# Forward pass of RWKV, feed-forward, SGU, attention and PEER expert layers

A Trainium2 kernel in raw Bass, and a series of changes to it. Each change is traced through the code, then its result is given.

The program runs six stages, from `rwkv` to `peer`, over 512 rows of 1024 values held in `X`. Python first records the calls for each engine in a `Queue`; `flush` later emits them with semaphore waits, where a `Tok` stands for one increment of a queue's own semaphore and a `Landed` for 16 on a DMA's semaphore. `S`, `V` and `G` are chained, so each entry also waits for the queue's preceding compute entry. Buffers and PSUM banks rotate through `Turns`, and a place's `free` holds the tokens that its next user waits for. In `peer`, 96 early expert units are interleaved with the top-k work by `between`, write their results to `Ad`, and are closed off by `fence` before their memory is used again.

## The inputs

The reference program's inputs, by name, type and shape:

~~~text
x: float32 [1, 512, 1024]
norm_gains: float32 [2, 4, 1024]
rwkv_mix: float32 [1, 6, 1024]
rwkv_w_rkv: float32 [1, 3, 1024, 1024]
rwkv_w0: float32 [1, 1024]
rwkv_w1: float32 [1, 1024, 64]
rwkv_w2: float32 [1, 64, 1024]
rwkv_a0: float32 [1, 1024]
rwkv_a1: float32 [1, 1024, 64]
rwkv_a2: float32 [1, 64, 1024]
rwkv_g1: float32 [1, 1024, 160]
rwkv_g2: float32 [1, 160, 1024]
rwkv_k_k: float32 [1, 1024]
rwkv_k_a: float32 [1, 1024]
rwkv_r_k: float32 [1, 16, 64]
rwkv_gn_w: float32 [1, 1024]
rwkv_gn_b: float32 [1, 1024]
rwkv_w_o: float32 [1, 1024, 1024]
sgu_w_in: float32 [1, 1024, 2048]
sgu_b_in: float32 [1, 2048]
sgu_ln_w: float32 [1, 1024]
sgu_ln_b: float32 [1, 1024]
sgu_ws: float32 [1, 8, 128, 128]
sgu_bs: float32 [1, 8, 128]
sgu_w_out: float32 [1, 1024, 1024]
ffn_w_gate: float32 [2, 1024, 2816]
ffn_w_up: float32 [2, 1024, 2816]
ffn_w_down: float32 [2, 2816, 1024]
c_2: float32 [1, 1024]
ada_w_2: float32 [1, 1024, 6144]
ada_b_2: float32 [1, 6144]
norm1_g_2: float32 [1, 1024]
w_in_2: float32 [1, 1024, 2240]
mla_q_lat_g_2: float32 [1, 384]
mla_w_q_up_2: float32 [1, 384, 768]
mla_kv_lat_g_2: float32 [1, 256]
mla_w_kv_up_2: float32 [1, 256, 1024]
mla_q_g_2: float32 [1, 192]
mla_k_g_2: float32 [1, 192]
diff_q_g_2: float32 [1, 64]
diff_k_g_2: float32 [1, 64]
diff_lq1_2: float32 [1, 64]
diff_lk1_2: float32 [1, 64]
diff_lq2_2: float32 [1, 64]
diff_lk2_2: float32 [1, 64]
diff_subln_g_2: float32 [1, 128]
w_out_2: float32 [1, 1024, 1024]
norm2_g_2: float32 [1, 1024]
peer_w_q_2: float32 [1, 1024, 2048]
peer_sub_keys_2: float32 [1, 8, 2, 128, 128]
peer_u_2: float32 [1, 16384, 1024]
peer_v_2: float32 [1, 16384, 1024]
~~~

## The kernel

This version passes the check below. Parts that the changes do not touch are left out, as marked.

~~~python
from contextlib import ExitStack
import numpy as np
import concourse.bass as bass
from concourse import mybir
F32 = mybir.dt.float32
R32 = mybir.dt.float32r
U8 = mybir.dt.uint8
U32 = mybir.dt.uint32
BF16 = mybir.dt.bfloat16
ALU = mybir.AluOpType
ACT = mybir.ActivationFunctionType
AX = mybir.AxisListType
T = 512
D = 1024
NT = T // 128
KD = D // 128
BASE = 16512
KB = 1024
AT_X, AT_RAW, AT_SPLIT, AT_PHASE, AT_CONST = 0, 16, 32, 56, 194
AHEAD = 2
NEARLY = 96
E_HALF = float(np.exp(-0.5))
LEVELS = (1, 2, 4, 8, 16, 32, 64)
VEC1 = (("ng00", 8), ("ng02", 8), ("ng10", 8), ("ng12", 8), ("mix", 48), ("w0", 8), ("a0", 8), ("kk", 8),
        ("ka", 8), ("rk", 8))
VEC2 = (("bin", 8), ("adab", 48), ("n1", 8), ("n2", 8), ("qlat", 3), ("kvlat", 2), ("qg", 1), ("kg", 1),
        ("subln", 1), ("c", 8))
class Tok:
    def __init__(self, queue, at):
        self.queue, self.at = queue, at
class Landed:
    def __init__(self, sem, value):
        self.sem, self.value = sem, value
class DmaSem:
    def __init__(self, sem):
        self.sem, self.value = sem, 0
def flat(w):
    if w is None:
        return []
    if isinstance(w, (Tok, Landed)):
        return [w]
    return [y for x in w for y in flat(x)]
class Queue:
    def __init__(self, sem, chained=False):
        self.sem, self.items, self.named, self.chained, self.done = sem, [], set(), chained, None
    def __call__(self, fn, *args, w=None, **kw):
        waits = flat(w)
        if self.chained and self.done is not None:
            waits.append(self.done)
        for t in waits:
            if isinstance(t, Tok):
                t.queue.named.add(t.at)
        before = self.done
        self.done = tok = Tok(self, len(self.items))
        self.items.append((fn, args, kw, waits, None))
        self.before = before
        return tok
    def dma(self, fn, out, in_, dsem, w=None):
        self(fn, out, in_, w=w)
        self.items[-1] = self.items[-1][:4] + (dsem.sem,)
        self.done = self.before
        dsem.value += 16
        return Landed(dsem.sem, dsem.value)
    def last(self):
        return self.done
    def count(self):
        self.rank, n = {}, 0
        for i in sorted(self.named):
            n += 1
            self.rank[i] = n
    def flush(self, eng):
        seen = {}
        for i, (fn, args, kw, waits, dsem) in enumerate(self.items):
            need = {}
            for t in waits:
                sem, value = (t.queue.sem, t.queue.rank[t.at]) if isinstance(t, Tok) else (t.sem, t.value)
                if need.get(id(sem), (sem, 0))[1] < value:
                    need[id(sem)] = (sem, value)
            for k, (sem, value) in need.items():
                if seen.get(k, 0) < value:
                    eng.wait_ge(sem, value)
                    seen[k] = value
            ins = fn(*args, **kw)
            if dsem is not None:
                ins.then_inc(dsem, 16)
            elif i in self.named:
                ins.then_inc(self.sem, 1)
class Place:
    def __init__(self, ap, dsem=None):
        self.ap, self.dsem, self.busy, self.last = ap, dsem, False, []
    @property
    def free(self):
        return self.last
    @free.setter
    def free(self, toks):
        self.last, self.busy = toks, False
class Turns:
    def __init__(self, places):
        self.places, self.n = places, 0
    def get(self):
        p = self.places[self.n % len(self.places)]
        self.n += 1
        assert not p.busy
        p.busy = True
        return p
def program(nc, I, out, ctx, first="rwkv", last="peer"):
    def sem(name):
        return ctx.enter_context(nc.semaphore(name))
    M, SP = Queue(sem("s_pe")), Queue(sem("s_sp"))
    S, V, G = (Queue(sem(n), chained=True) for n in ("s_act", "s_dve", "s_pool"))
    pe, act, dve, pool, sp = nc.tensor, nc.scalar, nc.vector, nc.gpsimd, nc.sync
    def place(name, kb, shape, dt=F32):
        return nc.alloc_sbuf_tensor_at(name, shape, dt, offset=BASE + kb * KB)
    X = place("x_rows", AT_X, [128, 4, D])[:, :, :]
    raws = Turns([Place(place(f"raw{i}", AT_RAW + 4 * i, [128, 1024])[:, :], DmaSem(sem(f"s_w{i}")))
                  for i in range(4)])
    splits = Turns([Place([place(f"w{n}{i}", AT_SPLIT + 8 * i + 4 * h, [128, 1024], R32)[:, :]
                           for h, n in enumerate("hl")]) for i in range(3)])
    views = {}
    def f(kb, cols):
        if (kb, cols) not in views:
            views[kb, cols] = place(f"f{kb}_{cols}", AT_PHASE + kb, [128, cols])
        return views[kb, cols][:, :]
    def fF(kb, k=8):
        return f(kb, k * 512).rearrange("p (k t) -> p k t", k=k)
    def fT(kb):
        return f(kb, 4 * D).rearrange("p (t d) -> p t d", t=4)
    def pair(name, kb, k):
        return [place(f"{name}_{n}", AT_PHASE + kb + 2 * k * h, [128, k, 512], R32)[:, :, :]
                for h, n in enumerate("hl")]
    psum = Turns([Place(ctx.enter_context(nc.psum_tensor(f"bank{i}", [128, 512], F32))[:, :]) for i in range(8)])
    at_c = [AT_CONST * KB]
    def sb(name, shape, dt=F32):
        size = int(np.prod(shape[1:])) * (1 if dt == U8 else 4)
        t = nc.alloc_sbuf_tensor_at(name, shape, dt, offset=BASE + at_c[0])
        at_c[0] += -(-size // 32) * 32
        return t
# ... lines 138 to 140 left out
    vec2 = sb("vec2", [128, 128])
    masks = sb("masks", [128, 10, 128], U8)
    gb0 = sb("gb0", [128, D])
    gb1 = sb("gb1", [128, D])
    small = sb("small", [128, 416])
    s_c = DmaSem(sem("s_c"))
    s_g0 = DmaSem(sem("s_g0"))
    s_g1 = DmaSem(sem("s_g1"))
    s_x = DmaSem(sem("s_x"))
    s_o = DmaSem(sem("s_o"))
    s_m = DmaSem(sem("s_m"))
    extra = f(0, 2048)
    raw = [extra[:, 0:128], extra[:, 128:256]]
# ... lines 154 to 174 left out
    for v, dst in enumerate((vec1, vec2)):
# ... lines 176 to 178 left out
        b.free = [vec_ready]
    vec_ready = V(dve.tensor_copy, masks[:, :, :].rearrange("p a b -> p (a b)"), extra[:, 256:1536], w=c_all)
    extra_free = vec_ready
    def vec(name, k):
        v, at = stacks[name]
        return (vec1, vec2)[v][:, at + k:at + k + 1]
    def bcol(dst, vector, dsem, w):
        return SP.dma(sp.dma_start, dst, vector.partition_broadcast(128), dsem, w=w)
    turn = [0]
    def evac(out_, in_, w, scale=None):
        turn[0] += 1
        if turn[0] % 2:
            if scale is None:
                return S(act.copy, out_, in_, w=w)
            return S(act.activation, out_, in_, ACT.Copy, scale=scale, w=w)
        if scale is None:
            return V(dve.tensor_copy, out_, in_, w=w)
        return V(dve.tensor_scalar, out_, in_, scale, None, ALU.mult, w=w)
# ... lines 197 to 199 left out
    def plan(W, rows, n0, n1, split=True):
        groups = []
        for g0 in range(n0, n1, 512):
            gw = min(512, n1 - g0)
            per, k, group = 1024 // gw, 0, []
            while k < len(rows):
                kn = 1
                while kn < per and k + kn < len(rows) and rows[k][1] == 128 and rows[k + kn][1] == 128:
                    kn += 1
                group.append(len(chunks))
                chunks.append((W, rows, k, kn, g0, gw, split))
                k += kn
            groups.append((g0, gw, group))
        plans.append((rows, groups, split))
    def fetch():
        W, rows, k, kn, g0, gw, split = chunks[len(staged)]
        slot = raws.get()
        r0, rn = rows[k]
        dst = slot.ap[0:rn, 0:kn * gw].rearrange("p (k n) -> p k n", k=kn)
        src = W[r0:r0 + kn * rn, g0:g0 + gw].rearrange("(k p) n -> p k n", k=kn)
        here = SP.dma(sp.dma_start, dst, src, slot.dsem, w=slot.free)
        if not split:
            staged.append((dst, None, here, slot))
            return
# ... lines 224 to 229 left out
    def chunk(i):
        while len(staged) < min(i + 1 + AHEAD, len(chunks)):
            fetch()
        return staged[i]
# ... lines 234 to 271 left out
    def two_parts(src, parts, k, w, eng=None):
        th = S(act.copy, parts[0][:, k, :], src, w=w)
        return [th, V(dve.tensor_tensor, parts[1][:, k, :], src, parts[0][:, k, :].bitcast(F32), ALU.subtract,
                      w=[w, th])]
    def rows_of(n):
        return [(r, min(128, n - r)) for r in range(0, n, 128)]
    def rstd(cols, n, eps, w, view=None):
        c = small[:, cols] if view is None else view
        t = V(dve.tensor_scalar, c, c, 1.0 / n, eps, ALU.mult, ALU.add, w=w)
        t = S(act.sqrt, c, c, w=t)
        return V(dve.reciprocal, c, c, w=t)
    def rms_rows(src, n, junk, at, w):
        for tt in range(NT):
            t = S(act.activation, junk, src(tt), ACT.Square, accum_out=small[:, at + tt:at + tt + 1],
                  w=[w(tt) if callable(w) else w, ])
        return rstd(slice(at, at + NT), n, 1e-6, t)
# ... lines 288 to 316 left out
    def norm_rows(x, tmp, w):
        r = rms_rows(lambda tt: x[:, tt, :], D, tmp[:, 0, :], 0, w)
        return [V(dve.tensor_scalar, tmp[:, tt, :], x[:, tt, :], small[:, tt:tt + 1], None, ALU.mult, w=r)
                for tt in range(NT)]
    def norm_fm(x, tmp, dst, gain, w, shift=None, temps=None):
        ts = norm_rows(x, tmp, w)
        take = split_take(dst, gain, shift, temps)
        got = to_fm(lambda tt, ft: tmp[:, tt, ft * 128:(ft + 1) * 128], KD, None, None, lambda tt: ts[tt], take)
        return [split_take.done[k] for k in range(KD)] if shift is not None else got
    gb = {"free0": None, "free1": None}
    def post_add(h, junk, h_done, gvec, x_w):
        gt = bcol(gb0[:, :], gvec, s_g0, gb["free0"])
        r = rms_rows(lambda tt: h[:, tt, :], D, junk, 0, h_done)
        ts = []
        for tt in range(NT):
            t = V(dve.scalar_tensor_tensor, h[:, tt, :], h[:, tt, :], small[:, tt:tt + 1], gb0[:, :],
                  ALU.mult, ALU.mult, w=[r, gt])
            ts.append(V(dve.tensor_tensor, X[:, tt, :], X[:, tt, :], h[:, tt, :], ALU.add, w=[t, x_w]))
        gb["free0"] = ts[-1]
        return ts
    def ffn_plan(i):
        for g0 in range(0, 2816, 512):
            for W in (I["ffn_w_gate"][i], I["ffn_w_up"][i]):
                plan(W, rows_of(D), g0, min(g0 + 512, 2816))
        plan(I["ffn_w_down"][i], rows_of(2816), 0, D)
# ... lines 342 to 352 left out
            def gate(j, m, b, t, g0=g0):
                j += g0 // 128
                at[j] = p = tmp.get()
                ready[j] = S(act.activation, p.ap, b, ACT.Silu, w=[t, p.free])
                return ready[j]
            def up(j, m, b, t, g0=g0):
                j += g0 // 128
                p = at[j]
                e = V(dve.tensor_tensor, p.ap, p.ap, b, ALU.mult, w=[t, ready[j]])
                ready[j] = p.free = two_parts(p.ap, a2, j, e)
                return e
# ... lines 364 to 368 left out
        def take(tt, n0, n, b, t):
            e = evac(o[:, tt, n0:n0 + n], b, [t, last])
            done[tt].append(e)
            return e
        gemm("T", lambda k: (a2[0][:, k, :], a2[1][:, k, :]), take, lambda k: ready[k])
        return post_add(o, f(0, D), lambda tt: [done[tt], M.last()], I["norm_gains"][i, 3], x_done)
    def rwkv_plan():
        W = I["rwkv_w_rkv"][0]
        plan(W[1], rows_of(D), 0, D)
        plan(W[0], rows_of(D), 0, D)
        for n, width in (("w", 64), ("a", 64)):
            plan(I[f"rwkv_{n}1"][0], rows_of(D), 0, width)
            plan(I[f"rwkv_{n}2"][0], rows_of(width), 0, D, split=False)
        plan(I["rwkv_g1"][0], rows_of(D), 0, 160)
        plan(W[2], rows_of(D), 0, D)
        plan(I["rwkv_g2"][0], rows_of(160), 0, D, split=False)
        plan(I["rwkv_w_o"][0], rows_of(D), 0, D)
    def rwkv(x_done):
# ... lines 387 to 402 left out
        def mixed(i):
            ts = []
            for k in range(KD):
                p = mt.get()
                e = V(dve.scalar_tensor_tensor, p.ap, xx[:, k, :], vec("mix", i * 8 + k), h[:, k, :],
                      ALU.mult, ALU.add, w=[xd[k], p.free])
                e = two_parts(p.ap, xs, k, [e, xs_free[k]])
                p.free = e
                ts.append(e)
            return ts
        def xs_of(k):
            return xs[0][:, k, :], xs[1][:, k, :]
        def to(dst, toks, w=None):
            def take(j, m, b, t):
                toks[j] = evac(dst[:, j, :], b, [t, w])
                return toks[j]
            return take
# ... lines 420 to 422 left out
        def project(i, take, kind="F"):
            ts = mixed(i)
            reads = gemm(kind, xs_of, take, lambda k: ts[k])
            for k in range(KD):
                xs_free[k] = [reads[k]]
# ... lines 428 to 430 left out
            def t1(tt, n0, n, b, t):
                got[tt] = S(act.copy, mid_rows[:, tt, :], b, w=[t, lof[0]])
                return got[tt]
# ... lines 434 to 443 left out
        def expand(width, md, take):
            rows = rows_of(width)
            gemm("F", lambda k: lo[k][0:rows[k][1], :], take, lambda k: md[k])
            lof[0] = [M.last()]
        pt_ = [f(132, 512), f(134, 512), f(136, 512)]
        sv = small[:, 128:160].rearrange("p (k c) -> p k c", k=8)
# ... lines 450 to 454 left out
        def keys(k):
            a = V(dve.tensor_scalar, ta[:, k, :], k_[:, k, :], vec("kk", k), None, ALU.mult, w=kt[k])
            c = S(act.activation, pt_[0], ta[:, k, :], ACT.Square, w=[a, tf[0]])
            b = psum.get()
            m = M(pe.matmul, b.ap, bones[:, :], pt_[0], start=True, stop=True, w=[c, b.free])
            c = S(act.sqrt, pt_[1], b.ap, w=m)
            b.free = [c]
            c = V(dve.tensor_scalar, pt_[1], pt_[1], 1e-12, None, ALU.max, w=c)
            c = V(dve.reciprocal, pt_[1], pt_[1], w=c)
            tf[0] = dn[k] = [m, V(dve.tensor_tensor, ta[:, k, :], ta[:, k, :], pt_[1], ALU.mult, w=c)]
        def decays(k):
# ... lines 466 to 469 left out
            c = V(dve.scalar_tensor_tensor, pt_[0], r_[:, k, :], vec("rk", k), k_[:, k, :], ALU.mult, ALU.mult,
                  w=[c, rt[k]])
            if not bonus_bank:
                bonus_bank.append(psum.get())
            b = bonus_bank[0]
# ... lines 475 to 490 left out
            c3 = S(act.activation, se[:, k, :], se[:, k, :], ACT.Exp, w=c2)
            c = V(dve.tensor_tensor, p4, p4, sv[:, k].unsqueeze(2).to_broadcast([128, 4, 128]),
                  ALU.subtract, w=[c1, c2])
            d = V(dve.tensor_tensor, lw[:, k, :], pt_[1], lw[:, k, :], ALU.subtract, w=c)
# ... lines 495 to 505 left out
        def fin_w(j, m, b, t):
            e = S(act.activation, lw[:, j, :], b, ACT.Sigmoid, bias=vec("w0", j), w=t)
            wt[j] = V(dve.tensor_scalar, lw[:, j, :], lw[:, j, :], -E_HALF, None, ALU.mult, w=e)
            return e
        def fin_a(j, m, b, t):
            at[j] = S(act.activation, aa[:, j, :], b, ACT.Sigmoid, bias=vec("a0", j), w=[t, x_read])
            return at[j]
# ... lines 513 to 521 left out
        def take_v(tt, n0, n, b, t):
            vt[(tt, n0)] = evac(v_[:, tt, n0:n0 + n], b, [t, [dn[k] for k in range(KD)]])
            return vt[(tt, n0)]
        project(2, take_v, "T")
        gg = h
        expand(160, md, to(gg, gt, [V.last()]))
        alld = [[dn[k] for k in range(KD)], [bt[k] for k in range(KD)], M.last()]
        sc_done = bonus_t = alld
        ra, ka, aa_, ba = r_, k_, ta, aa
        gw = bcol(gb0[:, :], I["rwkv_gn_w"][0], s_g0, M.last())
        gbias = bcol(gb1[:, :], I["rwkv_gn_b"][0], s_g1, M.last())
        bkT = [[f(16 + 8 * q, 1024), f(20 + 8 * q, 1024)] for q in range(2)]
        bk_free = [alld, alld]
        tr = {}
        def turn_bk(c):
            for src, dst, name in ((ba, bkT[c % 2][0], "b"), (ka, bkT[c % 2][1], "k")):
                for half in range(2):
                    b = psum.get()
                    for q in range(4):
                        t = M(pe.transpose, b.ap[:, q * 128:(q + 1) * 128],
                              src[:, half * 4 + q, c * 128:(c + 1) * 128], ident[:, :], w=[alld, b.free])
                    tr[name, c, half] = evac(dst[:, half * 512:(half + 1) * 512], b.ap, [t, bk_free[c % 2]])
                    b.free = [tr[name, c, half]]
        ST = f(128, 1024).rearrange("p (k v) -> p k v", k=8)
        Yc = f(132, 512)
        Sq = f(134, 512)
        names = ("AT", "AK", "RB", "RK", "X", "XT", "W")
        Tq = [{n: s[:, i * 512:(i + 1) * 512].rearrange("p (h x) -> p h x", h=4) for i, n in enumerate(names)}
              for s in (f(32, 4096), f(48, 4096))]
        Gs, U = f(46, 512), f(62, 512)
        z = [V(dve.memset, f(128, 1024), 0.0, w=alld)]
        for s in (32, 48):
            z.append(V(dve.memset, f(s, 4096)[:, 0:2048], 0.0, w=alld))
        def mk(i):
            return masks[:, i, :].unsqueeze(1).to_broadcast([128, 4, 128])
        STRICT, INCL, M1T = 7, 8, 9
        idb = ident[:, :].unsqueeze(1).to_broadcast([128, 4, 128])
        free = [None, None]
        gfree = ufree = ycf = None
        vend = []
        st_tok = {0: z[0], 1: z[0]}
        for ch in range(4):
            cs = slice(ch * 128, (ch + 1) * 128)
            turn_bk(ch)
            for gp in range(2):
                pairs = range(4 * gp, 4 * gp + 4)
                have = [{}, {}]
                for q in range(2):
                    B = Tq[q]
                    pr = slice(64 * q, 64 * q + 64)
                    for n, l_, r__, mask in (("AT", ba, aa_, STRICT), ("AK", ka, aa_, STRICT),
                                             ("RB", ba, ra, INCL), ("RK", ka, ra, INCL)):
                        b = psum.get()
                        for i, pf in enumerate(pairs):
                            t = M(pe.matmul, b.ap[:, i * 128:(i + 1) * 128], l_[pr, pf, cs], r__[pr, pf, cs],
                                  start=True, stop=True, w=[alld, b.free])
                        e = V(dve.copy_predicated, B[n], mk(mask), b.ap.rearrange("p (h x) -> p h x", h=4),
                              w=[t, z, free[q]])
                        b.free = [e]
                        have[q][n] = e
                    e = G(pool.tensor_copy, B["XT"], idb, w=[free[q], alld])
                    have[q]["XT"] = V(dve.copy_predicated, B["XT"], mk(M1T), B["AT"], w=[e, have[q]["AT"]])
                for q in range(2):
                    B = Tq[q]
# ... lines 586 to 591 left out
                for li in range(1, len(LEVELS)):
                    for q in range(2):
                        B = Tq[q]
# ... lines 595 to 600 left out
                    for q in range(2):
                        B = Tq[q]
                        b = psum.get()
                        for i in range(4):
                            t = M(pe.matmul, b.ap[:, i * 128:(i + 1) * 128], B["XT"][:, i, :], B["W"][:, i, :],
                                  start=True, stop=True, w=[have[q]["W"], have[q]["XT"], b.free])
                        have[q]["X"] = V(dve.copy_predicated, B["X"], mk(li),
                                         b.ap.rearrange("p (h x) -> p h x", h=4), w=t)
                        b.free = [have[q]["X"]]
                    for q in range(2):
                        B = Tq[q]
# ... lines 612 to 619 left out
                for i, pf in enumerate(pairs):
                    if ch:
                        M(pe.matmul, b.ap[:, i * 128:(i + 1) * 128], aa_[:, pf, cs], ST[:, pf, :], start=True,
                          stop=False, w=[st_tok[gp], b.free], skip_group_check=True)
                    for q in range(2):
                        hc = slice(pf * 128 + 64 * q, pf * 128 + 64 * q + 64)
                        t = M(pe.matmul, b.ap[:, i * 128 + 64 * q:i * 128 + 64 * q + 64], Tq[q]["AK"][:, i, :],
                              v_[:, ch, hc], start=not ch, stop=True, w=[have[q]["AK"], vw, b.free],
                              skip_group_check=True)
                e = S(act.copy, Gs, b.ap, w=[t, gfree])
# ... lines 630 to 640 left out
                for i, pf in enumerate(pairs):
                    if ch:
                        M(pe.matmul, b.ap[:, i * 128:(i + 1) * 128], ra[:, pf, cs], ST[:, pf, :], start=True,
                          stop=False, w=[st_tok[gp], b.free], skip_group_check=True)
                    for q in range(2):
                        o = slice(i * 128 + 64 * q, i * 128 + 64 * q + 64)
                        hc = slice(pf * 128 + 64 * q, pf * 128 + 64 * q + 64)
                        M(pe.matmul, b.ap[:, o], Tq[q]["RB"][:, i, :], U[:, o], start=not ch, stop=False,
                          w=[have[q]["RB"], ue, b.free], skip_group_check=True)
                        yt = M(pe.matmul, b.ap[:, o], Tq[q]["RK"][:, i, :], v_[:, ch, hc], start=False, stop=True,
                               w=[have[q]["RK"]], skip_group_check=True)
                yb = b
                free = [yt, yt]
                if ch < 3:
                    b = psum.get()
                    for i, pf in enumerate(pairs):
                        o = slice(i * 128, (i + 1) * 128)
                        fc = slice(pf * 128, (pf + 1) * 128)
                        M(pe.matmul, b.ap[:, o], bkT[ch % 2][0][:, fc], U[:, o], start=True, stop=False,
                          w=[tr["b", ch, gp], b.free], skip_group_check=True)
                        t = M(pe.matmul, b.ap[:, o], bkT[ch % 2][1][:, fc], v_[:, ch, fc], start=False, stop=not ch,
                              w=[tr["k", ch, gp]], skip_group_check=True)
                        if ch:
                            t = M(pe.matmul, b.ap[:, o], ident[:, :], ST[:, pf, :], start=False, stop=True,
                                  skip_group_check=True)
                    bb = b.ap.rearrange("p (h x) -> p h x", h=4)
                    es = []
                    for q in range(2):
                        pr = slice(64 * q, 64 * q + 64)
                        es.append(V(dve.tensor_tensor, ST[pr, 4 * gp:4 * gp + 4, pr], bb[pr, :, pr],
                                    se[pr, 4 * gp:4 * gp + 4, ch].unsqueeze(2).to_broadcast([64, 4, 64]), ALU.mult,
                                    w=[t, st_tok[gp], sc_done]))
                    st_tok[gp] = es
                    b.free = es
                ufree = M.last()
                bk_free[ch % 2] = [ufree]
                y8 = yb.ap.rearrange("p (h x) -> p h x", h=8)
# ... lines 678 to 680 left out
                e = V(dve.tensor_scalar, mu, mu, 1.0 / 64, None, ALU.mult, w=e)
                e = V(dve.tensor_tensor, c8, y8, mu.unsqueeze(2).to_broadcast([128, 8, 64]), ALU.subtract,
                      w=[e, alld])
                yb.free = [e]
# ... lines 685 to 703 left out
        def take_g(ft, b, t):
            p = gy.get()
            e = V(dve.tensor_tensor, p.ap, b, gg[:, ft, :], ALU.mult, w=[t, gdone, p.free, gt[ft]])
            yd[ft] = p.free = two_parts(p.ap, yF, ft, [e, gdone])
            return e
# ... lines 709 to 711 left out
        def take_o(tt, n0, n, b, t):
            e = evac(o[:, tt, n0:n0 + n], b, [t, gdone])
            od[tt].append(e)
            return e
# ... lines 716 to 718 left out
    def sgu_plan():
        plan(I["sgu_w_in"][0], rows_of(D), D, 2 * D)
        plan(I["sgu_w_in"][0], rows_of(D), 0, D)
        plan(I["sgu_w_out"][0], rows_of(D), 0, D)
# ... lines 723 to 750 left out
        def take_u(j, m, b, t):
            ud[j] = S(act.activation, u[:, j, :], b, ACT.Gelu, bias=vec("bin", j), w=[t, start])
            return ud[j]
# ... lines 754 to 756 left out
        def take_v(tt, n0, n, b, t):
            p = btmp.get()
            e = V(dve.tensor_tensor, p.ap, b, bb0[:, n0 - D:n0 - D + n], ALU.add, w=[t, bl, p.free, start])
            vd[tt, n0 - D] = S(act.activation, v[:, tt, n0 - D:n0 - D + n], p.ap, ACT.Gelu, w=[e, start])
            p.free = [vd[tt, n0 - D]]
            return e
# ... lines 763 to 794 left out
        def take_o(tt, n0, n, b, t):
            e = evac(o[:, tt, n0:n0 + n], b, t)
            od[tt].append(e)
            return e
# ... lines 799 to 801 left out
    def ada_plan():
        for g in range(12):
            plan(I["ada_w_2"][0], rows_of(D), g * 512, g * 512 + 512, split=False)
# ... lines 805 to 844 left out
    def attn_plan():
        plan(I["w_in_2"][0], rows_of(D), 0, 2240)
        plan(I["mla_w_q_up_2"][0], rows_of(384), 0, 768)
        plan(I["mla_w_kv_up_2"][0], rows_of(256), 0, 1024)
        plan(I["w_out_2"][0], rows_of(D), 0, D)
# ... lines 850 to 857 left out
        def take_p(tt, n0, n, b, t):
            e = evac(pj[:, tt, n0:n0 + n], b, [t, start])
            pd[tt].append(e)
            return e
# ... lines 862 to 907 left out
        def take_q(tt, n0, n, b, t):
            e = evac(qt_[:, tt, n0:n0 + n], b, [t, start])
            td[tt].append(e)
            return e
        def take_kv(tt, n0, n, b, t):
            e = evac(kv[:, tt, n0:n0 + n], b, [t, start])
            td[tt].append(e)
            return e
# ... lines 916 to 939 left out
            def bc(v_, n, m):
                return v_.unsqueeze(2).to_broadcast([128, n, m])
# ... lines 942 to 1078 left out
        def take_x(tt, n0, n, b, t):
            e = V(dve.tensor_tensor, tmp[:, tt, n0:n0 + n], b, gb0[:, n0:n0 + n], ALU.mult, w=[t, g1, fence])
            xn[tt].append(V(dve.tensor_tensor, X[:, tt, n0:n0 + n], X[:, tt, n0:n0 + n], tmp[:, tt, n0:n0 + n],
                            ALU.add, w=[e, x_done]))
            return e
# ... lines 1084 to 1086 left out
    def peer_plan():
        plan(I["peer_w_q_2"][0], rows_of(D), 0, 2048)
    def peer(x_done, md):
# ... lines 1090 to 1108 left out
        def take_q(j, m, b, t):
            qd[j] = evac(qF[:, j, :], b, [t, start])
            return qd[j]
# ... lines 1112 to 1115 left out
        def take(n):
            o[0] += n
            return A5[:, o[0] - n:o[0]]
# ... lines 1119 to 1132 left out
        stage = [f(96 + 16 * i, 4096).rearrange("p (j t) -> p j t", j=128) for i in range(2)]
        s_st = [DmaSem(sem(f"s_st{i}")) for i in range(2)]
        stf = [start, start]
        Gd = nc.dram_tensor("coefs", [16, 128, 128 * 32], F32, kind="Internal").ap()
# ... lines 1137 to 1141 left out
        Ad = nc.dram_tensor("acts", [NEARLY, 128, T], F32, kind="Internal").ap()
        ring_free = [M.last(), S.last(), V.last()]
        Eu = Turns([Place(place(f"eu{q}", AT_RAW + 4 * q, [128, 1024])[:, :], DmaSem(sem(f"s_eu{q}")))
                    for q in range(3)])
        Et = Turns([Place([place(f"et{n}{q}", AT_RAW + 12 + 8 * q + 4 * h, [128, 1024], R32)[:, :]
                           for h, n in enumerate("hl")]) for q in range(2)])
        Eg = Turns([Place(place(f"eg{q}", AT_RAW + 28 + 2 * q, [128, 512])[:, :], DmaSem(sem(f"s_eg{q}")))
                    for q in range(4)])
        for r in (Eu, Et, Eg):
            for p in r.places:
                p.free = ring_free
        awritten = []
        def turn_rows(u, ul, tb):
            es = []
# ... lines 1156 to 1169 left out
        def activate(tb, es, dst, w):
            b = psum.get()
            for k in range(KD):
                for i, (up, hp) in enumerate(((0, 0), (0, 1), (1, 0))):
                    t = M(pe.matmul, b.ap, tb.ap[up][:, k * 128:(k + 1) * 128], hF[hp][:, k, :],
                          start=k == 0 and i == 0, stop=k == 7 and i == 2, w=[es[k // 4], b.free])
            tb.free = [t]
            e = S(act.activation, dst, b.ap, ACT.Gelu, w=[t, w])
            b.free = [e]
            return e
        early = {}
        def early_load(j):
            u = Eu.get()
            early[j] = [u, SP.dma(sp.dma_start, u.ap, Ud[:, j, :], u.dsem, w=u.free)]
        def early_turn(j):
            tb = Et.get()
            early[j] = [tb, turn_rows(*early[j], tb)]
        def early_unit(j):
            if j + 2 < NEARLY:
                early_load(j + 2)
            if j + 1 < NEARLY:
                early_turn(j + 1)
            g = Eg.get()
            e = activate(*early.pop(j), g.ap, g.free)
            g.free = [G.dma(pool.dma_start, Ad[j], g.ap, g.dsem, w=e)]
            awritten.append(g.free)
        early_load(0)
        early_load(1)
        early_turn(0)
        ahead = [lambda j=j: early_unit(j) for j in range(NEARLY)]
        def between(n=1):
            for _ in range(n):
                if ahead:
                    ahead.pop(0)()
        prev = None
        prev_t = None
        written = []
        for tt in range(NT):
            sd = []
# ... lines 1209 to 1220 left out
            for s in range(16):
                m0, m1 = sv[:, s * 16:s * 16 + 8], sv[:, s * 16 + 8:s * 16 + 16]
                i0, i1 = si[:, s * 16:s * 16 + 8].bitcast(U32), si[:, s * 16 + 8:s * 16 + 16].bitcast(U32)
                a = V(dve.max, m0, sc[:, s, :], w=w0)
                a2 = V(dve.max_index, i0, m0, sc[:, s, :], w=a)
                a = V(dve.match_replace, sc[:, s, :], m0, sc[:, s, :], -3.0e38, w=a2)
                a = V(dve.max, m1, sc[:, s, :], w=a)
                ms.append(V(dve.max_index, i1, m1, sc[:, s, :], w=a))
                if s % 2:
                    between()
            a = V(dve.tensor_copy, sif, si.bitcast(U32), w=ms[-1])
            s4 = sv.rearrange("p (h s n) -> p h s n", h=8, s=2)
            f4 = sif.rearrange("p (h s n) -> p h s n", h=8, s=2)
            fr = []
            for h in range(8):
                ch = cand[:, h * 256:(h + 1) * 256]
                c3 = ch.rearrange("p (a b) -> p a b", a=16)
                b_ = V(dve.tensor_tensor, c3, s4[:, h, 0, :].unsqueeze(2).to_broadcast([128, 16, 16]),
                       s4[:, h, 1, :].unsqueeze(1).to_broadcast([128, 16, 16]), ALU.add, w=[ms[-1], a])
                m0, m1 = fv[:, h * 16:h * 16 + 8], fv[:, h * 16 + 8:h * 16 + 16]
                i0, i1 = fp[:, h * 16:h * 16 + 8].bitcast(U32), fp[:, h * 16 + 8:h * 16 + 16].bitcast(U32)
                b_ = V(dve.max, m0, ch, w=b_)
                b_ = V(dve.max_index, i0, m0, ch, w=b_)
                b_ = V(dve.match_replace, ch, m0, ch, -3.0e38, w=b_)
                b_ = V(dve.max, m1, ch, w=b_)
                fr.append(V(dve.max_index, i1, m1, ch, w=b_))
                between()
            fpu = fp.bitcast(U32)
            au, bu = fa.bitcast(U32), fb.bitcast(U32)
            x1 = V(dve.tensor_single_scalar, au, fpu, 4, ALU.logical_shift_right, w=fr[-1])
            x2 = V(dve.tensor_single_scalar, bu, fpu, 15, ALU.bitwise_and, w=fr[-1])
            x1 = V(dve.tensor_copy, fa, au, w=x1)
            x2 = V(dve.tensor_copy, fb, bu, w=x2)
            c4 = cand.rearrange("p (h k a) -> p h k a", h=8, k=16)
            e = fr[-1]
            for src, half, dst, xw in ((fa, 0, ii, x1), (fb, 1, jj, x2)):
                s3 = src.rearrange("p (h k) -> p h k", h=8)
                for h in range(8):
                    c3 = cand[:, h * 256:(h + 1) * 256].rearrange("p (k a) -> p k a", k=16)
                    e1 = V(dve.tensor_tensor, c3, s3[:, h, :].unsqueeze(2).to_broadcast([128, 16, 16]),
                           iob.unsqueeze(1).to_broadcast([128, 16, 16]), ALU.is_equal, w=[e, xw, it])
                    e1 = V(dve.tensor_tensor, c3, c3, f4[:, h, half, :].unsqueeze(1).to_broadcast([128, 16, 16]),
                           ALU.mult, w=[e1, a])
                    if h % 2:
                        between()
                e = V(dve.tensor_reduce, dst, cand.rearrange("p (k a) -> p k a", a=16), AX.X, ALU.add, w=e1)
            ije = e
            fv3 = fv.rearrange("p (h k) -> p h k", h=8)
            sw3 = sw.rearrange("p (h k) -> p h k", h=8)
            g3 = gt_.rearrange("p (h k) -> p h k", h=8)
            y = V(dve.tensor_tensor, sw3, fv3, fv3[:, :, 0:1].to_broadcast([128, 8, 16]), ALU.subtract,
                  w=[fr[-1], prev])
            y = S(act.activation, sw, sw, ACT.Exp, w=y)
            y = V(dve.tensor_reduce, mz[:, 0:8], sw3, AX.X, ALU.add, w=y)
            y = V(dve.reciprocal, mz[:, 0:8], mz[:, 0:8], w=y)
            y = V(dve.tensor_tensor, g3, sw3, mz[:, 0:8].unsqueeze(2).to_broadcast([128, 8, 16]), ALU.mult, w=y)
            b = psum.get()
            for i, src in enumerate((ii, jj, gt_)):
                t = M(pe.transpose, b.ap[:, i * 128:(i + 1) * 128], src, ident[:, :], w=[ije, y, b.free])
            te = V(dve.tensor_copy, gb0[:, 144:528], b.ap[:, 0:384], w=[t, prev_t, it])
            b.free = [te]
            prev = [t, y, te]
            for part in range(4):
                sp_ = part % 2
                for q in range(0, 32, 4):
                    b = psum.get()
                    for x in range(4):
                        c = part * 32 + q + x
                        p = oh.get()
                        oi, oj = p.ap
                        on, eng = (G, pool) if c % 4 == 0 else (V, dve)
                        a1 = on(eng.tensor_scalar, oi, iot, trs[0][:, c:c + 1], 0.0, ALU.is_equal, ALU.add,
                                w=[te, it, p.free])
                        a2 = V(dve.tensor_scalar, oj, iot, trs[1][:, c:c + 1], trs[2][:, c:c + 1], ALU.is_equal,
                               ALU.mult, w=[te, it, p.free])
                        t = M(pe.matmul, b.ap[:, x * 128:(x + 1) * 128], oi, oj, start=True, stop=True,
                              w=[a1, a2, b.free])
                        p.free = [t]
                    e = S(act.copy, stage[sp_][:, :, q:q + 4].rearrange("p j t -> p t j"),
                          b.ap.rearrange("p (t j) -> p t j", t=4), w=[t, stf[sp_]])
                    b.free = [e]
                    if q % 16 == 12:
                        between()
                prev_t = [a1, a2, G.last()]
                wd = SP.dma(sp.dma_start, Gd[tt * 4 + part], stage[sp_].rearrange("p j t -> p (j t)"), s_st[sp_], w=e)
                stf[sp_] = [wd]
                written.append(wd)
        between(NEARLY)
        fence = [written, awritten, M.last(), V.last(), S.last(), G.last(), start]
        NG = 64
        def slots(kb, n, name, cols):
            return Turns([Place(f(kb + q * cols // 256, cols), DmaSem(sem(f"{name}{q}"))) for q in range(n)])
        Ub, Vb, Gb = slots(48, 3, "s_u", 1024), slots(60, 3, "s_v", 1024), slots(72, 2, "s_gd", 2048)
        gl = slots(124, 6, "s_gl", 512)
        Cb = Turns([Place([place(f"coef{n}{q}", AT_PHASE + 92 + 8 * q + 4 * h, [128, 1024], R32)[:, :]
                           for h, n in enumerate("hl")]) for q in range(2)])
        Tb = Turns([Place([place(f"ut{n}{q}", AT_PHASE + 108 + 8 * q + 4 * h, [128, 1024], R32)[:, :]
                           for h, n in enumerate("hl")]) for q in range(2)])
        Vs = Turns([Place([place(f"vs{n}{q}", AT_RAW + 8 * q + 4 * h, [128, 1024], R32)[:, :]
                           for h, n in enumerate("hl")]) for q in range(5)])
        for r in (Ub, Vb, Gb, Tb, Cb, Vs, gl):
            for p in r.places:
                p.free = flat(fence)
        Y = fT(32)
        z = [G(pool.memset, Y[:, tt, :], 0.0, w=fence) for tt in range(NT)]
        yt = {(tt, n): z[tt] for tt in range(NT) for n in range(2)}
        pend = None
        def outputs(c, vs, cd):
            for n in range(2):
                for tt in range(NT):
                    b = psum.get()
                    for x in range(2):
                        v, vw = vs[x]
                        for i, (cp, vp) in enumerate(((0, 0), (0, 1), (1, 0))):
                            t = M(pe.matmul, b.ap, c.ap[cp][:, x * 512 + tt * 128:x * 512 + (tt + 1) * 128],
                                  v.ap[vp][:, n * 512:(n + 1) * 512], start=x == 0 and i == 0,
                                  stop=x == 1 and i == 2, w=[b.free, vw, cd[x]])
                    e = V(dve.tensor_tensor, Y[:, tt, n * 512:(n + 1) * 512], Y[:, tt, n * 512:(n + 1) * 512], b.ap,
                          ALU.add, w=[t, yt[tt, n]])
# ... lines 1340 to 1342 left out
        def loads(g):
            if g % 2 == 0:
                gd_ = Gb.get()
                loads.gd = gd_, SP.dma(sp.dma_start, gd_.ap.rearrange("p (h x) -> p h x", h=16),
                                       Gd.rearrange("h i x -> i h x")[:, :, 64 * g:64 * g + 128], gd_.dsem,
                                       w=gd_.free)
            us, vs = [], []
            for x in range(2):
                if 2 * g < NEARLY:
                    u = gl.get()
                    us.append((u, SP.dma(sp.dma_start, u.ap, Ad[2 * g + x], u.dsem, w=u.free)))
                else:
                    u = Ub.get()
                    us.append((u, SP.dma(sp.dma_start, u.ap, Ud[:, 2 * g + x, :], u.dsem, w=u.free)))
                v = Vb.get()
                vl = SP.dma(sp.dma_start, v.ap, Vd[:, 2 * g + x, :], v.dsem, w=v.free)
                p = Vs.get()
                t1 = S(act.copy, p.ap[0], v.ap, w=[vl, p.free])
# ... lines 1361 to 1365 left out
        for g in range(NG):
# ... lines 1367 to 1369 left out
            cd, tts = [], []
            whole = 2 * g >= NEARLY
            if whole:
                for x in range(2):
                    tb = Tb.get()
                    tts.append((tb, turn_rows(*us[x], tb)))
            for x in range(2):
# ... lines 1377 to 1390 left out
                cd.append([e1, e2])
            if pend is not None:
                outputs(*pend)
            pend = (c, vs, cd)
# ... lines 1395 to 1403 left out
    stages = ["rwkv", "ffn0", "sgu", "ffn1", "attn", "peer"]
    run = stages[stages.index(first):stages.index(last) + 1]
    xd = SP.dma(sp.dma_start, X, I["x"][0].rearrange("(t p) d -> p t d", p=128), s_x)
    xd = [xd, vec_ready]
    for s in run:
        if s == "attn" or (s == "peer" and "attn" not in run):
            ada_plan()
        if s[:3] == "ffn":
# ... lines 1412 to 1415 left out
    for s in run:
        if s in ("attn", "peer") and md is None:
            md = ada()
        if s == "rwkv":
# ... lines 1420 to 1434 left out
    def _(eng):
        M.flush(eng)
    @block.scalar
    def _(eng):
        S.flush(eng)
    @block.vector
    def _(eng):
        V.flush(eng)
    @block.gpsimd
    def _(eng):
        G.flush(eng)
    @block.sync
    def _(eng):
        SP.flush(eng)
# ... lines 1449 to 1468 left out
def kernel(**inputs):
# ... lines 1470 to 1473 left out
    for name, a in list(inputs.items()) + list(constants().items()):
        a = np.ascontiguousarray(a)
        arrays[f"in_{name}"] = a
        aps[name] = nc.dram_tensor(f"in_{name}", a.shape, mybir.dt.from_np(a.dtype), kind="ExternalInput").ap()
    out = nc.dram_tensor("out_0", (1, T, D), F32, kind="ExternalOutput").ap()
# ... lines 1479 to 1483 left out
~~~

## The check

Each version is built for the chip and then run in the instruction-level simulator with its race detector on. The run must end, and the outputs must be finite and agree with the reference within bounds. A version can fail by a data race (a PSUM bank conflict among them), a semaphore race, a deadlock, NaN or inf, wrong values, a read of memory that it has not written, or a refusal by the build. The simulator fills memory that was never written with NaN and refuses most reads of bytes that still belong to an earlier tile.

## Change 1, to the kernel above

~~~diff
--- before.py
+++ after.py
@@ -42,27 +42,24 @@
     return [y for x in w for y in flat(x)]
 class Queue:
     def __init__(self, sem, chained=False):
-        self.sem, self.items, self.named, self.chained, self.done = sem, [], set(), chained, None
+        self.sem, self.items, self.named, self.chained = sem, [], set(), chained
     def __call__(self, fn, *args, w=None, **kw):
         waits = flat(w)
-        if self.chained and self.done is not None:
-            waits.append(self.done)
+        if self.chained and self.items:
+            waits.append(self.last())
         for t in waits:
             if isinstance(t, Tok):
                 t.queue.named.add(t.at)
-        before = self.done
-        self.done = tok = Tok(self, len(self.items))
+        tok = Tok(self, len(self.items))
         self.items.append((fn, args, kw, waits, None))
-        self.before = before
         return tok
     def dma(self, fn, out, in_, dsem, w=None):
-        self(fn, out, in_, w=w)
+        tok = self(fn, out, in_, w=w)
         self.items[-1] = self.items[-1][:4] + (dsem.sem,)
-        self.done = self.before
         dsem.value += 16
         return Landed(dsem.sem, dsem.value)
     def last(self):
-        return self.done
+        return Tok(self, len(self.items) - 1)
     def count(self):
         self.rank, n = {}, 0
         for i in sorted(self.named):
~~~

The change drops the `done` and `before` fields from `Queue`, so that a chained queue's wait and `last()` both name the newest entry in `items`, DMA entries included. Two things are to be checked: whether every entry that a `Tok` names increments its queue's own semaphore in `flush`, and whether every call of `last()` comes when its queue already holds an entry.

In `flush`, an entry with a `dsem` gets only `ins.then_inc(dsem, 16)`; the branch that increments `self.sem` is an `elif` for the other entries. `count` still ranks every index in `named`. `G` is chained, and `early_unit` puts `G.dma(pool.dma_start, Ad[j], g.ap, g.dsem, w=e)` on it.

Units 0 and 1 run at `s` = 1 and 3 of the first tile. The next printed `G` entry after unit 0's DMA is unit 1's DMA, and `waits.append(self.last())` makes it wait for unit 0's entry. With r named entries before that one, its rank is r + 1, but `s_pool` stops at r. All further increments come from entries behind this wait on Pool itself, so Pool never moves. Unit 5 reuses the second `Eg` place, so its Gelu waits for unit 1's landing and ScalarE stops; the others starve.

The printed `last()` calls all follow entries on their queues. `G.last()` in `prev_t` can also name a DMA, but Pool has stopped before that.

Verdict: it deadlocks.

Result: the version deadlocked.

~~~text
DeadlockException: Deadlock detected!
simulate(): machine quiescent with 5 timeline(s) still parked — deadlock:
  Core 0: PL waits for an instruction of its own.
  Core 0: PL is stuck at I-38091 (DMACopy, kernel.py:80): s_pool (Sem104) is 52 and must be >= 53. PL I-38162 (TensorScalarPtr, kernel.py:80) would add 1, but comes 47 instructions after this wait, on the same engine; 259 more instructions would add to it.
  Core 0: PE is stuck at I-10670 (EventSemaphore, just before kernel.py:80): s_act (Sem102) is 1077 and must be >= 1079. ACT I-23625 (Activation, kernel.py:80) would add 1, but comes 1 instruction after I-23624, where ACT is stuck; 764 more instructions would add to it.
[cut]
~~~

## Change 2, to the kernel above

~~~diff
--- before.py
+++ after.py
@@ -1299,14 +1299,11 @@
                     e = S(act.copy, stage[sp_][:, :, q:q + 4].rearrange("p j t -> p t j"),
                           b.ap.rearrange("p (t j) -> p t j", t=4), w=[t, stf[sp_]])
                     b.free = [e]
-                    if q % 16 == 12:
-                        between()
                 prev_t = [a1, a2, G.last()]
                 wd = SP.dma(sp.dma_start, Gd[tt * 4 + part], stage[sp_].rearrange("p j t -> p (j t)"), s_st[sp_], w=e)
                 stf[sp_] = [wd]
                 written.append(wd)
-        between(NEARLY)
-        fence = [written, awritten, M.last(), V.last(), S.last(), G.last(), start]
+        fence = [written, M.last(), V.last(), S.last(), G.last(), start]
         NG = 64
         def slots(kb, n, name, cols):
             return Turns([Place(f(kb + q * cols // 256, cols), DmaSem(sem(f"{name}{q}"))) for q in range(n)])
~~~

The change removes the `between()` call in the `part` loop, the closing `between(NEARLY)`, and `awritten` from `fence`. Two things are to be checked: whether the remaining `between()` calls run all `NEARLY` units before `fence` is built, and whether the loads from `Ad` and the first writes over the `Eg` buffers stay ordered after the last DMAs from `Eg` into `Ad`.

Each `tt` still calls `between()` 8 times in the `s` loop, 8 times over `h`, and 8 times in the compare loops (two halves, four odd `h`). That is 24 per tile and 96 over four tiles, which equals `NEARLY`, so all units run before `fence` is built.

A unit's landing token goes to `g.free` and `awritten`. Each of the 4 `Eg` places serves 24 units, and unit j + 4 waits for unit j's landing; units 92 to 95 have no follower. `G.last()` does not cover them: it names a compare of the `part` loop, and no `G` entry waits for these landings. `fence` thus covers 23 of each place's 24 landings.

The first `Eg` place lies at `AT_RAW` + 28 KB, and so does the low half of `Vs` place 3 (8 * 3 + 4). `loads(1)` takes that place with `p.free` equal to the fence, and `outputs` reads `v.ap[vp]` with `vp` = 1, so this half is refilled. The refill is unordered against unit 92's DMA read: a data race. The loads of `Ad` 92 to 95 share the fault, but only in `loads(46)` and `loads(47)`.

Verdict: it fails with a data race.

Result: the version failed with a data race.

~~~text
RaceCondition: Single-core race (core 0)
WRITE(vsl3_197) without proper synchronization with prior op READ(eg0_171) that updates s_eg0 to 384, but this WRITE only waited on s_eg0 >= 368. The prior op is SDMA packets on SWDGE queue 0 (qPoolDynamic) engines 0,1,2,3,4,5,6,7,8,9,10,11,12,13,14,15 (#92 on engine 0).
Prior Instruction I-38741 :  PL DMACopy wait:S[s_act]>=1450 out=[dt.float32@acts_set+6029312:[[512, 128], [1, 512]]] in=[dt.float32@eg0_171_set:[[512, 128], [1, 512]]] queue=qPoolDynamic mode=Copy oob_is_err=True cce_op=AluOpType.bypass single_packet=False ant_dge_precooked=False  update:S[s_eg0]+=16
[cut]
~~~

## Change 3, to the kernel above

~~~diff
--- before.py
+++ after.py
@@ -1244,7 +1244,6 @@
                 b_ = V(dve.match_replace, ch, m0, ch, -3.0e38, w=b_)
                 b_ = V(dve.max, m1, ch, w=b_)
                 fr.append(V(dve.max_index, i1, m1, ch, w=b_))
-                between()
             fpu = fp.bitcast(U32)
             au, bu = fa.bitcast(U32), fb.bitcast(U32)
             x1 = V(dve.tensor_single_scalar, au, fpu, 4, ALU.logical_shift_right, w=fr[-1])
@@ -1261,8 +1260,6 @@
                            iob.unsqueeze(1).to_broadcast([128, 16, 16]), ALU.is_equal, w=[e, xw, it])
                     e1 = V(dve.tensor_tensor, c3, c3, f4[:, h, half, :].unsqueeze(1).to_broadcast([128, 16, 16]),
                            ALU.mult, w=[e1, a])
-                    if h % 2:
-                        between()
                 e = V(dve.tensor_reduce, dst, cand.rearrange("p (k a) -> p k a", a=16), AX.X, ALU.add, w=e1)
             ije = e
             fv3 = fv.rearrange("p (h k) -> p h k", h=8)
~~~

The change removes the `between()` calls from the candidate loop and the index-compare loops, leaving those in the `s` loop, the `part` loop and the closing `between(NEARLY)`. Two things are to be checked: whether every early unit is still issued before `fence` collects `awritten`, and whether units run back to back still wait for their `Eu`, `Et`, `Eg` and `psum` places to be released.

Each `tt` keeps 8 calls in the `s` loop and 8 in the `part` loop, at `q` = 12 and 28 of four parts. Four tiles give 64 calls, and `ahead` starts with 96 units, so 32 remain after the loops. `between(NEARLY)` tries 96 pops, each guarded by `if ahead:`, and stands above `fence`. All 32 run there, and `awritten` holds 96 landing tokens when `fence` takes it.

`ahead.pop(0)` keeps the units in the order 0 to 95, so `Eu`, `Et` and `Eg` are taken in an unchanged sequence. Back to back, `early_load` still waits on `u.free`, the Gelu waits on `g.free`, which is the landing of the unit four before, and each matmul waits on `b.free`. `activate` sets `tb.free = [t]` and `b.free = [e]` before it returns, and the `part` loop sets `b.free = [e]` for its bank. That loop's 32 `psum.get()` calls per tile go round all 8 banks, and in the kernel above they meet `assert not p.busy`, so the left-out lines hold no bank either when the closing units start. Every token comes from a call already recorded, so each wait points backwards in recording order and no circle can form.

Verdict: it passes the check.

Result: the version passed the check.

## Change 4, to the kernel above

~~~diff
--- before.py
+++ after.py
@@ -50,19 +50,16 @@
         for t in waits:
             if isinstance(t, Tok):
                 t.queue.named.add(t.at)
-        before = self.done
-        self.done = tok = Tok(self, len(self.items))
+        tok = Tok(self, len(self.items))
         self.items.append((fn, args, kw, waits, None))
-        self.before = before
         return tok
     def dma(self, fn, out, in_, dsem, w=None):
-        self(fn, out, in_, w=w)
+        tok = self(fn, out, in_, w=w)
         self.items[-1] = self.items[-1][:4] + (dsem.sem,)
-        self.done = self.before
         dsem.value += 16
         return Landed(dsem.sem, dsem.value)
     def last(self):
-        return self.done
+        return Tok(self, len(self.items) - 1)
     def count(self):
         self.rank, n = {}, 0
         for i in sorted(self.named):
~~~

The change stops `Queue` from updating `done` and makes `last()` return a token for the newest entry in `items`, while the chained test still reads `self.done`. Two things are to be checked: whether dependent neighbours on `S`, `V` and `G` still get a wait between them, and whether every entry that `last()` names increments its queue's own semaphore in `flush`.

`__init__` sets `self.done` to `None`, and no printed line assigns it afterwards. The test `self.chained and self.done is not None` is therefore false for every call, and `S`, `V` and `G` keep only the waits passed as `w`. In `rms_rows`, four passes issue an `ACT.Square` activation into one `junk`, which `norm_rows` supplies as `tmp[:, 0, :]`. Their `w` is the caller's; no pass names the token `t` of the pass before it. The first and second Square write the same bytes with no semaphore between them, which is a data race. No printed line reads those Squares back from `junk`, so the order of this pair changes no value that they use; the check's race detector refuses it.

A DMA entry increments only its `dsem`. In the first tile, `G.last()` in `prev_t` follows the `between()` at `q` = 28 and names a unit's DMA, which `count` ranks although `s_pool` never receives that increment. This second fault would deadlock, but it lies in `peer`, the last stage, and `rms_rows` already serves earlier stages.

Verdict: it fails with a data race.

Result: the version failed with a data race.

~~~text
RaceCondition: Single-core race (core 0)
WRITE(f64_4096_73) without proper synchronization with prior op WRITE(f64_4096_73) which is Activation instruction #1, but this WRITE is only synchronized with Activation instructions through #0.
Prior Instruction I-20224 : ACT Activation wait:S[s_dve]>=4 out=[dt.float32@f64_4096_73_set:[[4096, 128], [1, 1024]], dt.float32@small_67_set:[[416, 128], [1, 1]]] in=[dt.float32@x_rows_49_set:[[4096, 128], [1, 1024]], 0, 1, 0] func=ActivationFunctionType.Square 
Current Instruction I-20225 : ACT Activation out=[dt.float32@f64_4096_73_set:[[4096, 128], [1, 1024]], dt.float32@small_67_set+1:[[416, 128], [1, 1]]] in=[dt.float32@x_rows_49_set+1024:[[4096, 128], [1, 1024]], 0, 1, 0] func=ActivationFunctionType.Square 
~~~

## Change 5, to the kernel above

~~~diff
--- before.py
+++ after.py
@@ -62,7 +62,7 @@
         dsem.value += 16
         return Landed(dsem.sem, dsem.value)
     def last(self):
-        return self.done
+        return Tok(self, len(self.items) - 1)
     def count(self):
         self.rank, n = {}, 0
         for i in sorted(self.named):
~~~

The change makes `Queue.last()` return a token for the newest entry in `items` instead of `self.done`, and leaves the chained wait on `self.done`. Two things are to be checked: whether the entry that `G.last()` names in `prev_t` and `fence` increments `s_pool` when flushed, and whether every queue holds at least one entry when its `last()` is called.

In the `part` loop, `q` = 28 satisfies `q % 16 == 12`, so `between()` runs just before `prev_t = [a1, a2, G.last()]`. The first tile makes 32 `between()` calls, so in its last part the newest `G` entry is unit 31's `G.dma`. `flush` gives such an entry `then_inc(dsem, 16)` and no increment of `s_pool`, while `count` ranks it once a wait names it.

That wait is `te` of the second tile, `w=[t, prev_t, it]`. Let r named entries precede the DMA: `te` needs `s_pool` at r + 1, and only r increments come before. The next increment belongs to the second tile's first `pool` compare, but its `w=[te, it, p.free]` waits for `te`. VectorE waits for Pool, Pool waits for VectorE, and PE's matmul waits for that compare as `a1`: a deadlock.

In `fence`, the newest `G` entry is a compare, since 3 tiles of 32 calls use up all 96 units. The printed `last()` calls all come after entries on their queues; `vec_ready` already fills `V`, for example.

Verdict: it deadlocks.

Result: the version deadlocked.

~~~text
DeadlockException: Deadlock detected!
simulate(): machine quiescent with 17 timeline(s) still parked — deadlock:
  core 0 I-12813: parked on SemWait { wait: SyncWait { sync_type: semaphore, id: 104, ant_name: Some("s_pool"), wait_mode: sem_ge_imm, wait_value: Some(86), wait_reg: None }, receive_overhead_ns: 12 }
  core 0 I-24245: parked on SemWait { wait: SyncWait { sync_type: semaphore, id: 100, ant_name: Some("s_pe"), wait_mode: sem_ge_imm, wait_value: Some(1479), wait_reg: None }, receive_overhead_ns: 4 }
  core 0 I-32734: parked on SemWait { wait: SyncWait { sync_type: semaphore, id: 104, ant_name: Some("s_pool"), wait_mode: sem_ge_imm, wait_value: Some(85), wait_reg: None }, receive_overhead_ns: 7 }
[cut]
~~~
